# A change to a kernel

A Trainium2 kernel in raw Bass. Each change is traced through the code before it is run; then its result is given, and at the end why.

## The inputs

From the reference program:

~~~python
D_MODEL = 1024
BATCH = 1
SEQ = 1024
DEPTH = 1
GRID_W = 64
CTX_LEN = 256
D_RWKV = 512
D_CONV = 512
RWKV_HEAD = 64
RWKV_HEADS = D_RWKV // RWKV_HEAD
CONV_WIDTH = 3
LORA_W = 64
LORA_A = 64
LORA_G = 128
N_EXPERTS = 16
EC_CAPACITY = 2
D_EXPERT = 1024
NORM_EPS = 1e-6
GN_EPS = 64e-5
RWKV_COLS = 3 * D_RWKV + LORA_W + LORA_A + LORA_G
CONV_COLS = 3 * D_CONV
D_IN = RWKV_COLS + CONV_COLS
HEAD_DIM = 64
A_HEADS = D_MODEL // (2 * HEAD_DIM)
A_KV_HEADS = max(1, A_HEADS // 4)
A_WINDOW = 128
B_HEADS = D_MODEL // (2 * HEAD_DIM)
B_PATTERNS = ((128, 1), (512, 4), (2048, 16))
BLOCK = 128
ROPE_THETA = 10000.0
EPS = 1e-6
NEG = -1e30
A_WIDTH = A_HEADS * HEAD_DIM
A_KV_WIDTH = A_KV_HEADS * HEAD_DIM
B_WIDTH = B_HEADS * HEAD_DIM
MIX_WIDTH = A_WIDTH + B_WIDTH
IN_SPLITS = (A_WIDTH, A_KV_WIDTH, A_KV_WIDTH, A_WIDTH, B_WIDTH, B_WIDTH, B_WIDTH, B_WIDTH)
IN_WIDTH = sum(IN_SPLITS)
_drawn_inputs = setup_inputs
def setup_inputs(seed=0):
    out = dict(first_inputs(seed))
    for name, value in second_inputs(seed + 1).items():
        if name != "x":
            out[name + "_2"] = value
    return out
def setup_inputs(seed=0):
    import zlib
    import numpy as np
    out = dict(_drawn_inputs(seed))
    spreads = {}
    factors = {'c_ctx': 3.86,
     'norm1_g': 5.147,
     'norm2_g': 8.0,
     'w_lora_up': 22.987,
     'a0': 2.817,
     'k_k': 24.163,
     'k_a': 5.674,
     'gn_g': 64.0,
     'gn_b': 64.0,
     'final_g': 2.77,
     'norm_gain_2': 3.054,
     'q_norm_a_2': 8.0,
     'k_norm_a_2': 8.0,
     'sinks_a_2': 200.0,
     'q_norm_b_2': 8.0,
     'k_norm_b_2': 8.0}
    for name, (base, spread) in spreads.items():
        noise = np.random.default_rng([zlib.crc32(name.encode()), seed]).standard_normal(out[name].shape)
        drawn = base * np.exp(spread * noise) if base else spread * noise
        out[name] = __import__('jax').numpy.asarray(drawn.astype(out[name].dtype))
    for name, factor in factors.items():
        out[name] = (out[name] * factor).astype(out[name].dtype)
    return out
~~~

## The kernel

This version passes the check below. Parts that the changes do not touch are left out, as marked.

~~~python
from contextlib import ExitStack
import numpy as np
import concourse.bass as bass
from concourse import mybir
F32 = mybir.dt.float32
F32R = mybir.dt.float32r
U32 = mybir.dt.uint32
ALU = mybir.AluOpType
ACT = mybir.ActivationFunctionType
AX = mybir.AxisListType.X
P = 128
D = 1024
KT = D // P
T = 1024
TT = T // P
# ... lines 16 to 20 left out
NCH = TA // C
NCC = TC // C
HD = 64
HP = 4
NRW = 14
NE = 16
CAP = 128
SECOND = 32
# ... lines 29 to 63 left out
def _rope_tables():
    half = HD // 2
# ... lines 66 to 70 left out
CL = 4
# ... lines 72 to 86 left out
NCONST = CONSTS.shape[1]
# ... lines 88 to 95 left out
ROWS2 = [("c", 8), ("c_ctx", 8), ("norm_gain_2", 8)]
class Chain:
    def __init__(self, eng, sem):
        self.eng, self.sem, self.n = eng, sem, 0
    def __call__(self, ins):
        self.n += 1
        ins.then_inc(self.sem, 1)
# ... lines 103 to 110 stand in the diff
    def new(self, name):
        self.held.append(self.nc.alloc_semaphore(name=name))
        return self.held[-1]
# ... lines 114 to 117 left out
def sems(nc, signals, *names):
    return [signals.new(n) for n in names]
def ring_sems(nc, signals, name, n):
    return [signals.new(f"{name}{i}") for i in range(n)]
def phase_project(nc, g, ctx0):
    NB = 4
    NX = TA // P
    WR, SR, RR, MR = 2, 3, 4, 2
# ... lines 126 to 138 left out
    FIRST = order.index(("rw", 8))
    turns = {FIRST + 2 + j: j for j in range(HP)}
    BLOCKS_OF = (range(0, 4), range(4, 8), range(8, 10))
    with ExitStack() as ctx:
# ... lines 143 to 147 left out
        sq = rest[:, 0, :]
        part = rest[:, 1, :].rearrange("p (r n) -> p r n", r=2)
        three = sb(nc, ctx, "x_rows", [P, 3, D])
        ss = sb(nc, ctx, "x_ss", [P, NX])
        rs = sb(nc, ctx, "x_rs", [P, NX])
# ... lines 153 to 155 left out
        wh = sb(nc, ctx, "w_in_hi", [P, SR, KT, P], F32R)
        wl = sb(nc, ctx, "w_in_lo", [P, SR, KT, P], F32R)
# ... lines 158 to 173 left out
        x_in = ring_sems(nc, ctx0, "pj_x_in", NX)
# ... lines 175 to 184 left out
        x_v = g.i["x"].rearrange("a (t p) d -> (a t) p d", p=P)
# ... lines 186 to 246 left out
        def _(act):
            at = sum(k for _, k in ROWS2)
            for n, name in enumerate(("w0", "a0", "k_a")):
                for d in range(2):
                    for half in range(2):
                        row = at + 8 * n + HP * half
                        flat = g.i[name][0] if name == "k_a" else g.i[name][0, d]
# ... lines 254 to 280 left out
            for k in range(KT):
                for lo, hi, j in COLS:
                    last = act.activation(hTh[:, k, lo:hi], xT[:, k, lo:hi], ACT.Identity, scale=a1[:, k, j:j + 1], bias=g.mod[:, k, j:j + 1])
# ... lines 284 to 525 left out
def phase_wkv(nc, g, ctx0):
# ... lines 527 to 530 left out
    W = HP * C
# ... lines 532 to 592 left out
        zeroed, halved, fade_done, chain_v, chain_a, chain_p = sems(
            nc, ctx0, "wk_zeroed", "wk_halved", "wk_faded", "wk_chain", "wk_chain_a", "wk_chain_p")
# ... lines 595 to 1061 left out
def phase_heads_out(nc, g, ctx0, blocks):
# ... lines 1063 to 1065 left out
    NBANK, RING = 6, 4
    NB = len(blocks)
    ROWS_OF = {4: 0, 5: 1, 10: 0, 11: 1}
    kinds = (["mean"] * NP_ + ["var"] + (["a0", "a1"] * HP + ["gate"] * HP) * 2 + ["wide", "bonus"] * NP_)
    seq, seen = {}, {}
    for q, kind in enumerate(kinds):
# ... lines 1072 to 1077 left out
        gt = sb(nc, ctx, "gate_t", [P, HP, T])
        sq = gt
# ... lines 1080 to 1087 left out
        w_in = ring_sems(nc, ctx0, "ada_in_second", RING)
# ... lines 1089 to 1094 left out
        free = ring_sems(nc, ctx0, "ho_bank_free", NBANK)
# ... lines 1096 to 1335 left out
def phase_mix_out(nc, g, ctx0):
    with ExitStack() as ctx:
        wraw, g1, w_in = g.wraw, g.g1, g.w_out_in
        wh = sb(nc, ctx, "w_out_hi", [P, KT, D], F32R)
        wl = sb(nc, ctx, "w_out_lo", [P, KT, D], F32R)
# ... lines 1341 to 1344 left out
        sq = sb(nc, ctx, "x1_sq", [P, D])
        ss = sb(nc, ctx, "x1_ss", [P, TT])
        rs = sb(nc, ctx, "x1_rs", [P, TT])
        xn = sb(nc, ctx, "x1n", [P, 2, D])
# ... lines 1349 to 1352 left out
        w_hi, w_lo, m_hi, m_lo, rw_in, chain_v, chain_a, first_lo = sems(
            nc, ctx0, "mo_w_hi", "mo_w_lo", "mo_mix_hi", "mo_mix_lo", "mo_router_in", "mo_chain", "mo_chain_a", "mo_first_lo")
        x_in = ring_sems(nc, ctx0, "mo_x_in", 2)
        st1 = ring_sems(nc, ctx0, "mo_x1_out", 2)
        stn = ring_sems(nc, ctx0, "mo_xn_out", 2)
        prod, x1_ok, sumsq, xn_ok, turned, h2_ok, logit, ex_ok, shifted, aff_ok, aff_t = sems(
# ... lines 1359 to 1361 left out
        x_v = g.i["x"].rearrange("a (t p) d -> (a t) p d", p=P)
# ... lines 1363 to 1395 left out
        def _(pe):
# ... lines 1397 to 1433 left out
            for t in range(TT):
                lo, rows = (t, NE) if t < TT // 2 else (t - 2, SECOND + NE)
# ... lines 1436 to 1439 left out
        def _(act):
# ... lines 1441 to 1453 left out
            for t in range(TT):
# ... lines 1455 to 1463 left out
                for k in range(KT):
                    last = act.activation(h2[:, t % 2, k, :], g.ps[4 + k // 4][:, (k % 4) * P:(k % 4 + 1) * P], ACT.Identity,
# ... lines 1466 to 1470 left out
        def _(dve):
            step = Chain(dve, chain_v)
            for q, k in enumerate(FROM):
                if q < 2:
                    at, rows = ((4, g.bT), (0, g.yT))[q]
                    dve.wait_ge(m_hi, q + 1)
                    dve.tensor_tensor(ml[:, 0, at:at + 4, :], rows[:, :, 0:P], mh[:, 0, at:at + 4, :], ALU.subtract).then_inc(first_lo, 1)
                dve.wait_ge(w_hi, q + 1)
                dve.tensor_tensor(wl[:, k, :], wraw[:, q % 3, :], wh[:, k, :], ALU.subtract).then_inc(w_lo, 1)
            step(dve.tensor_scalar(g.a2[:, :], g.mod[:, 32:40, 0], 1.0, None, ALU.add))
            step(dve.tensor_tensor(g.a2[:, :], g.a2[:, :], g.p("norm2_g"), ALU.mult))
            for t in range(TT):
                dve.wait_ge(prod, t + 1)
                dve.wait_ge(x_in[t % 2], 16 * (t // 2 + 1))
# ... lines 1485 to 1487 left out
                for h in range(2):
                    w = slice(h * 512, (h + 1) * 512)
                    last = dve.tensor_tensor(x1[:, t % 2, w], g.ps[2 * (t % 2) + h][:, :], g1[:, w], ALU.mult)
# ... lines 1491 to 1493 left out
                if t >= 2:
                    dve.wait_ge(turned, t - 1)
                step(dve.reciprocal(rs[:, t:t + 1], rs[:, t:t + 1]))
                dve.tensor_scalar(xn[:, t % 2, :], x1[:, t % 2, :], rs[:, t:t + 1], None, ALU.mult).then_inc(xn_ok, 1)
# ... lines 1498 to 1502 left out
            dve.tensor_tensor(aff[:, :, :], lg, wide(mx[:, :]), ALU.subtract).then_inc(shifted, 1)
# ... lines 1504 to 1508 left out
            dve.tensor_copy(g.affT[0:SECOND, :], g.ps[1][0:SECOND, :])
            step(dve.tensor_copy(g.affT[SECOND:SECOND + NE, :], g.ps[1][SECOND:SECOND + NE, :]))
            dve.tensor_copy(g.affT[0:NE, :], g.ps[0][0:NE, :])
def phase_experts(nc, g, ctx0):
    RING, RH = 6, 6
    PARTS = 4
    PART = KT // PARTS
    loads = []
    for e in range(NE):
        loads += [(kind, e, h) for kind in ("gate", "up") for h in range(PARTS)]
        if e >= 1:
            loads += [("down", e - 1, h) for h in range(PARTS)]
# ... lines 1521 to 1527 stand in the diff
        xsT = sb(nc, ctx, "xsT", [P, KT, P])
        xsl = sb(nc, ctx, "xsT_lo", [P, KT, P], F32R)
        xsh = sb(nc, ctx, "xsT_hi", [P, KT, P], F32R)
        sg = sb(nc, ctx, "sg", [P, D])
        hid = sb(nc, ctx, "hid", [P, D])
        hidh = sb(nc, ctx, "hidT_hi", [P, KT, P], F32R)
        hidl = sb(nc, ctx, "hidT_lo", [P, KT, P], F32R)
        o = sb(nc, ctx, "exp_out", [P, 2, D])
        vals = sb(nc, ctx, "vals", [SECOND + NE, CAP])
        idx = sb(nc, ctx, "idx", [SECOND + NE, CAP], U32)
        idxf = sb(nc, ctx, "idxf", [SECOND + NE, CAP])
        halves = sb(nc, ctx, "top_halves", [P, 2, 2, NE])
        taken = sb(nc, ctx, "top_taken", [P, NE])
        offset = sb(nc, ctx, "top_offset", [P, NE])
        w_in = ring_sems(nc, ctx0, "ex_w_in", RING)
        x_in = ring_sems(nc, ctx0, "ex_x_in", 2)
        (w_read, hi_ok, lo_ok, xs_t, xs_put, xs_hi, xs_ok, sig, gs, hid_ok, hid_t, hid_hi, hidT_ok, o_ok, added, top, top_t, later, flipped, picked, chain_v) = sems(
# ... lines 1545 to 1547 left out
        block = ctx.enter_context(nc.Block())
        def after(kind, e):
            return place[kind, e, PARTS - 1] + 1
        src = {"gate": g.i["exp_w_gate"], "up": g.i["exp_w_up"], "down": g.i["exp_w_down"]}
        tasks = {}
        for e in range(NE):
            tasks[after("gate", e)] = ("gate", e)
            tasks[after("up", e)] = ("up", e)
            tasks[after("down", e)] = ("down", e)
        @block.sync
        def _(sp):
# ... lines 1559 to 1565 stand in the diff
                if e >= 2:
                    pool.wait_ge(xs_t, e - 1)
# ... lines 1568 to 1574 stand in the diff
            for e in range(NE):
                if e + 2 < NE:
                    gather(e + 2)
                pool.wait_ge(o_ok, e + 1)
                if e >= 1:
                    pool.wait_ge(added, 16 * e)
                pool.indirect_dma_start(g.moe, bass.IndirectOffsetOnAxis(ap=g.idxT[:, e:e + 1], axis=0), o[:, e % 2, :], None,
                                        compute_op=ALU.add).then_inc(added, 16)
            pool.wait_ge(added, 16 * NE)
        @block.tensor
        def _(pe):
            def turn_xs(e):
                pe.wait_ge(x_in[e % 2], 16 * (e // 2 + 1))
# ... lines 1588 to 1601 left out
            def product(kind, e, bank, lhs_hi, lhs_lo):
                for h in range(PARTS):
                    n = place[kind, e, h]
                    pe.wait_ge(lo_ok, n + 1)
# ... lines 1606 to 1613 left out
            rows = SECOND + NE
            pe.transpose(g.ps[7][:, 0:rows], vals[:, :], g.c("ident")[0:rows, 0:rows])
            pe.transpose(g.ps[7][:, rows:2 * rows], idxf[:, :], g.c("ident")[0:rows, 0:rows]).then_inc(top_t, 1)
# ... lines 1617 to 1620 left out
            for e in range(NE + 1):
# ... lines 1622 to 1627 left out
                if e + 1 < NE:
# ... lines 1629 to 1635 left out
                if e < NE:
                    turn_hid(e)
        @block.scalar
        def _(act):
            def split(n):
                act.wait_ge(w_in[n % RING], 16 * (n // RING + 1))
# ... lines 1642 to 1648 stand in the diff
                for k in range(KT):
                    last = act.activation(xsT[:, k, :], g.ps[k // 4][:, (k % 4) * P:(k % 4 + 1) * P], ACT.Identity,
                                          scale=g.a2[:, k:k + 1], bias=g.mod[:, 24 + k, 0:1])
                last.then_inc(xs_put, 1)
                act.wait_ge(xs_put, e + 1)
                act.activation(xsh[:, :, :], xsT[:, :, :], ACT.Copy).then_inc(xs_hi, 1)
            for n in range(RH):
                split(n)
            put_xs(0)
            for n in range(1, len(loads) + 1):
                kind, e = tasks.get(n, ("", 0))
                if kind == "gate":
# ... lines 1661 to 1664 left out
                    act.activation(sg[:, 512:D], g.ps[3][:, :], ACT.Sigmoid).then_inc(sig, 1)
                if kind == "up" and e + 1 < NE:
                    put_xs(e + 1)
                turned = 0 if (kind, e) == ("up", 0) else e + 1 if kind == "down" and e + 1 < NE else -1
                if turned >= 0:
                    act.wait_ge(hid_t, turned + 1)
                    for q in range(2):
                        last = act.activation(hidh[:, 4 * q:4 * q + 4, :].rearrange("p k t -> p (k t)"), g.ps[q][:, :], ACT.Copy)
                    last.then_inc(hid_hi, 1)
                if n + RH - 1 < len(loads):
                    split(n + RH - 1)
        @block.vector
        def _(dve):
            step = Chain(dve, chain_v)
            def split(n):
# ... lines 1680 to 1686 stand in the diff
            def split_hid(e):
                dve.wait_ge(hid_hi, e + 1)
                for q in range(2):
                    last = dve.tensor_tensor(hidl[:, 4 * q:4 * q + 4, :].rearrange("p k t -> p (k t)"), g.ps[q][:, :],
                                             hidh[:, 4 * q:4 * q + 4, :].rearrange("p k t -> p (k t)"), ALU.subtract)
                last.then_inc(hidT_ok, 1)
            for r in range(CAP // 8):
                v = vals[:, 8 * r:8 * r + 8]
                step(dve.max(v, g.affT[:, :]))
                step(dve.max_index(idx[:, 8 * r:8 * r + 8], v, g.affT[:, :]))
                step(dve.match_replace(g.affT[:, :], v, g.affT[:, :], -1.0))
            dve.tensor_copy(idxf[:, :], idx[:, :]).then_inc(top, 1)
            dve.wait_ge(top_t, 1)
            turned = g.ps[7][:, 0:2 * (SECOND + NE)].rearrange("p (a n) -> p a n", a=2)
            dve.tensor_copy(halves[:, 1], turned[:, :, SECOND:SECOND + NE]).then_inc(later, 1)
            step(dve.tensor_copy(halves[:, 0], turned[:, :, 0:NE]))
# ... lines 1703 to 1711 left out
            dve.wait_ge(lo_ok, RH)
            for n in range(1, len(loads) + 1):
# ... lines 1714 to 1721 left out
                if kind == "up":
                    dve.wait_ge(gs, 2 * e + 2)
                    dve.wait_ge(w_read, n)
                    for q in range(2):
                        s = slice(q * 512, (q + 1) * 512)
                        last = dve.tensor_tensor(hid[:, s], hid[:, s], g.ps[4 + q][:, :], ALU.mult)
                    last.then_inc(hid_ok, 1)
                    if e + 1 < NE:
                        split_xs(e + 1)
                if kind == "down":
                    dve.wait_ge(w_read, n)
                    if e >= 2:
                        dve.wait_ge(added, 16 * (e - 1))
                    for q in range(2):
                        s = slice(q * 512, (q + 1) * 512)
                        last = dve.scalar_tensor_tensor(o[:, e % 2, s], g.ps[6 + q][:, :], g.valsT[:, e:e + 1], g.g2[:, s], ALU.mult, ALU.mult)
                    last.then_inc(o_ok, 1)
                turned = 0 if (kind, e) == ("up", 0) else e + 1 if kind == "down" and e + 1 < NE else -1
# ... lines 1740 to 1745 left out
AH, AKV, BH = 8, 2, 8
def phase_second_project(nc, g, ctx0):
    NB = len(BLOCKS)
    HT = TT // 2
    tiles = [(n, half * HT + t) for half in range(2) for n in range(NB) for t in range(HT)]
    pieces = [(half * NB + n, k) for half in range(2) for n in range(NB) for k in range(KT)]
    WR, SR = 4, 14
# ... lines 1753 to 1755 left out
    with ExitStack() as ctx:
        hTh = sb(nc, ctx, "h3_hi", [P, HT, KT, P], F32R)
        hTl = sb(nc, ctx, "h3_lo", [P, HT, KT, P], F32R)
        wh = sb(nc, ctx, "w2_hi", [P, SR, 512], F32R)
# ... lines 1760 to 1769 stand in the diff
        fg = g.kaT[:, 0:2, free]
# ... lines 1771 to 1787 stand in the diff
        (tab_in, gain_in, prod, squared, hroot, hsum, taken, rot, rturned, rput, chain_v, sig_ok) = sems(
            nc, ctx0, "sp_tab_in", "sp_gain_in", "sp_prod", "sp_squared", "sp_hroot", "sp_hsum", "sp_taken", "sp_rot",
            "sp_rturned", "sp_rput", "sp_chain", "sp_sig")
# ... lines 1791 to 1796 stand in the diff
        rots = [(n, t) for n, t in tiles if BLOCKS[n][2] in ROT]
        rot_no = {x: i for i, x in enumerate(rots)}
        gates = [(n, t) for n, t in tiles if BLOCKS[n][2] in ("ga", "gb")]
# ... lines 1800 to 1803 left out
        def wait_lo(eng, q):
            if q < KT and q % 2:
                eng.wait_ge(w_lo_first, q // 2 + 1)
            else:
                eng.wait_ge(w_lo, q // 2 + 1 if q < KT else q - KT // 2 + 1)
# ... lines 1809 to 1813 left out
                else:
                    eng.wait_ge(prod, HT * (blk + 1))
# ... lines 1816 to 1835 stand in the diff
                    sp.dma_start(rope[:, :, :, :], g.i["rope"].rearrange("p (t q c) -> p t q c", t=TT, q=4)).then_inc(tab_in, 16)
                    for i, name in enumerate(("q_norm_a_2", "k_norm_a_2", "q_norm_b_2", "k_norm_b_2")):
                        sp.dma_start(gains[:, i, :], g.i[name].to_broadcast([P, HD])).then_inc(gain_in, 16)
            sp.dma_start(g.window[:, :], g.i["bias"][:, FAR + 2 * P:FAR + 4 * P]).then_inc(g.win_in, 16)
            sp.dma_start(g.sinks[:, :], g.i["sinks_a_2"].to_broadcast([P, AH])).then_inc(g.win_in, 16)
        @block.gpsimd
        def _(pool):
            def load_h(t):
                pool.wait_ge(h_out, 32 * (t - HT + 1))
                pool.wait_ge(prod, HT * (NB - 1) + t - HT + 1)
                for part, dst in ((0, hTh), (1, hTl)):
# ... lines 1847 to 1857 stand in the diff
                    pool.dma_start(g.h3[part, t - HT], src[:, :, :].bitcast(F32).rearrange("p k t -> p (k t)")).then_inc(h_out, 16)
            for q, (blk, k) in enumerate(pieces):
                if q < KT and q % 2:
                    continue
                pool.wait_ge(w_hi, q + 1)
                wait_slot(pool, q)
                pool.tensor_tensor(wl[:, q % SR, 0:width(q)], w[:, q % WR, 0:width(q)], wh[:, q % SR, 0:width(q)], ALU.subtract).then_inc(w_lo, 1)
# ... lines 1865 to 1880 left out
        def _(pe):
# ... lines 1882 to 1890 left out
            def turn_rows(t):
                pe.wait_ge(scaled, t + 1)
                if t >= 1:
                    pe.wait_ge(h_lo, t)
# ... lines 1895 to 1897 left out
                mm.then_inc(turned, 1)
            turn_rows(0)
            for m, (n, t) in enumerate(tiles):
                blk, cols = m // HT, BLOCKS[n][1]
                if m < HT:
                    pe.wait_ge(h_lo, t + 1)
# ... lines 1904 to 1907 left out
                for k in range(KT):
# ... lines 1909 to 1911 left out
                    for p, (lhs, rhs) in enumerate(((hTl, wh), (hTh, wl), (hTh, wh))):
# ... lines 1913 to 1925 left out
                if m - 1 in LATER:
                    turn_rows(LATER[m - 1])
# ... lines 1928 to 1934 stand in the diff
                n, t = gates[i]
                act.wait_ge(taken, tiles.index((n, t)) + 1)
                half = t // HT
# ... lines 1938 to 1947 stand in the diff
            def high(t):
                act.wait_ge(turned, t + 1)
                if t > HT:
                    act.wait_ge(h_out, 32 * (t - HT))
                for i in range(2):
                    last = act.activation(parts_of(t)[0][:, 4 * i:4 * i + 4, :], g.ps[6 + i][:, :].rearrange("p (k t) -> p k t", t=P), ACT.Copy)
                last.then_inc(h_hi, 1)
            def store(i):
# ... lines 1956 to 1959 left out
                dst = {"qa": g.qaT, "kva": g.kaT, "qb": g.qbT, "kb": g.kbT}[kind]
                to, turned_tile = dst[:, :, t * P:(t + 1) * P], g.ps[4 + i % 2][:, 0:k * P].rearrange("p (k t) -> p k t", k=k)
                if kind == "qb":
                    to, turned_tile = to.rearrange("p k (r i) -> p k r i", r=CL), turned_tile.rearrange("p k (i r) -> p k r i", r=CL)
                act.activation(to, turned_tile, ACT.Copy).then_inc(rput, 1)
            root.n = 1
            act.activation(rs[:, 0, 0:1], g.c("eps"), ACT.Sqrt).then_inc(chain_a, 1)
# ... lines 1967 to 1986 left out
            for m, (n, t) in enumerate(tiles):
# ... lines 1988 to 1990 left out
                if kind in gain_of:
# ... lines 1992 to 1995 left out
                    act.activation(sq[:, 0:wide], bank[:, 0:wide], ACT.Square).then_inc(squared, 1)
                    act.wait_ge(hsum, i + 1)
                    act.activation(hrs[:, 0:wide // HD], hss[:, 0:wide // HD], ACT.Sqrt, scale=1.0 / HD, bias=g.c("eps")).then_inc(hroot, 1)
                elif kind in ("ga", "gb"):
# ... lines 2000 to 2005 stand in the diff
                if m == HT * NB:
                    for i in range(HT):
                        act.wait_ge(x2_out[i], 32)
# ... lines 2009 to 2021 left out
        def _(dve):
            step = Chain(dve, chain_v)
# ... lines 2024 to 2034 stand in the diff
                    hi, lo = (h[:, 4 * i:4 * i + 4, :] for h in parts_of(t))
                    last = dve.tensor_tensor(lo, g.ps[6 + i][:, :].rearrange("p (k t) -> p k t", t=P), hi, ALU.subtract)
                last.then_inc(h_lo, 1)
# ... lines 2038 to 2047 stand in the diff
            low(0)
            second_norm(1)
# ... lines 2050 to 2062 left out
            for m, (n, t) in enumerate(tiles):
                kind, bank = BLOCKS[n][2], g.ps[m % 4]
                if m == HT * NB:
                    for i in range(HT):
                        dve.wait_ge(x2_out[i], 32)
                    dve.wait_ge(h_out, 32 * HT)
                if kind in gain_of:
# ... lines 2070 to 2073 left out
                    dve.tensor_reduce(hss[:, 0:nh], sq[:, 0:wide].rearrange("p (h d) -> p h d", d=HD), AX, ALU.add).then_inc(hsum, 1)
# ... lines 2075 to 2083 left out
                    dve.tensor_tensor(q, bank[:, 0:wide].rearrange("p (h d) -> p h d", d=HD),
                                      hrs[:, 0:nh].unsqueeze(2).to_broadcast([P, nh, HD]), ALU.mult).then_inc(taken, 1)
# ... lines 2086 to 2096 left out
                    half = HD // 2
                    for h in range(2):
                        last = dve.tensor_tensor(o[:, :, h * half:(h + 1) * half], o[:, :, h * half:(h + 1) * half],
                                                 q[:, :, (1 - h) * half:(2 - h) * half], ALU.add)
                    if kind == "kva":
                        step(last)
                        last = dve.tensor_copy(twice[:, :, 1], o)
# ... lines 2104 to 2116 left out
def phase_second_attend(nc, g, ctx0):
    pairs = [(0, hp, t) for hp in range(AH // 2) for t in range(TT)] + [(1, hp, t) for t in range(TT) for hp in range(BH // 2)]
    NPAIR = len(pairs)
    CP = P // CL
    with ExitStack() as ctx:
# ... lines 2122 to 2152 left out
        def _(sp):
# ... lines 2154 to 2157 left out
            for t in range(TT - 2):
                rows = slice(t % CL * CP, t % CL * CP + CP)
# ... lines 2160 to 2164 left out
        def _(pe):
            def score(p):
# ... lines 2167 to 2171 left out
                for r in range(CL if f else 0):
                    for side in range(2):
                        half = slice(64 * side, 64 * side + 64)
# ... lines 2175 to 2177 left out
                for side in range(2):
                    half = slice(64 * side, 64 * side + 64)
# ... lines 2180 to 2230 left out
        def _(act):
            act.wait_ge(sunk, 1)
            def expo(i):
# ... lines 2234 to 2238 left out
                src = scores(i) if b else sa[:, t % 2, 2 * hp + i % 2, (2 * P - n):2 * P + 1]
                act.activation(pr[:, i % 4, 0:n + 1 - b], src, ACT.Exp, scale=-1.0, bias=m[:, i % 4:i % 4 + 1],
                               accum_out=l[:, i % 8:i % 8 + 1]).then_inc(exped, 1)
            def copy(i):
# ... lines 2243 to 2246 left out
                act.activation(pT[:, i % 4, 0:n, :].rearrange("p k t -> p (k t)"), g.ps[4 + i % 2][:, 0:n * P], ACT.Copy).then_inc(pcopied, 1)
# ... lines 2248 to 2254 left out
        def _(dve):
# ... lines 2256 to 2258 left out
            for q in range(2):
                last = dve.tensor_copy(sa[:, q, :, 2 * P], nsink[:, :])
            last.then_inc(sunk, 1)
            def soft(i):
                b, hp, t = pairs[i // 2]
                side = i % 2
# ... lines 2265 to 2272 left out
                first = 3.0e38 if b else nsink[:, 2 * hp + side:2 * hp + side + 1]
                dve.tensor_tensor_reduce(scores(i), score_bank(i)[:, 0:n], table, -1.0,
                                         first, ALU.add, ALU.min, m[:, i % 4:i % 4 + 1]).then_inc(maxed, 1)
# ... lines 2276 to 2296 left out
                if p >= 2:
                    finish(p - 2)
def phase_second_out(nc, g, ctx0):
# ... lines 2300 to 2306 stand in the diff
        wraw, w_in = g.wraw2, g.w_out2_in
        x_in = ring_sems(nc, ctx0, "so_x_in", 3)
        w_hi, w_lo, m_hi, m_lo, prod, ok, first_lo = sems(
            nc, ctx0, "so_w_hi", "so_w_lo", "so_mix_hi", "so_mix_lo", "so_prod", "so_ok", "so_first_lo")
        block = ctx.enter_context(nc.Block())
        out_v = g.out[0].rearrange("(t p) d -> t p d", p=P)
        @block.sync
        def _(sp):
            for k in range(3, KT):
                sp.wait_ge(w_lo, k - 2)
                sp.dma_start(wraw[:, k % 3, :], g.i["w_out_2"][0, k * P:(k + 1) * P, :]).then_inc(w_in[k % 3], 16)
            def store(t):
                sp.wait_ge(ok, t + 1)
                sp.dma_start(out_v[t], xin[:, t % 3, :]).then_inc(g.out_done[t % 3], 16)
            for t in range(TT):
                if t >= 3:
                    sp.wait_ge(g.out_done[t % 3], 16 * (t // 3))
                sp.dma_start(xin[:, t % 3, :], g.x2_rows[t]).then_inc(x_in[t % 3], 16)
# ... lines 2325 to 2331 left out
        def _(pe):
            for t in range(TT):
                pe.wait_ge(m_lo, t) if t else pe.wait_ge(first_lo, 1)
                if t >= 2:
                    pe.wait_ge(ok, t - 1)
# ... lines 2337 to 2345 left out
        def _(pool):
            for t in range(1, TT):
# ... lines 2348 to 2350 left out
                pool.tensor_tensor(ml[:, t % 2, :, :], g.mixT[:, :, t * P:(t + 1) * P], mh[:, t % 2, :, :], ALU.subtract).then_inc(m_lo, 1)
        @block.scalar
        def _(act):
            def split(t):
                if t >= 2:
                    act.wait_ge(prod, t - 1)
                act.activation(mh[:, t % 2, :, :], g.mixT[:, :, t * P:(t + 1) * P], ACT.Copy).then_inc(m_hi, 1)
            split(0)
            for k in range(KT):
                if k == 3:
                    split(1)
                act.wait_ge(w_in[k % 3], 16 * (k // 3 + 1))
                act.activation(wh[:, k, :], wraw[:, k % 3, :], ACT.Copy).then_inc(w_hi, 1)
# ... lines 2364 to 2366 left out
        def _(dve):
            dve.wait_ge(m_hi, 1)
            dve.tensor_tensor(ml[:, 0, :, :], g.mixT[:, :, 0:P], mh[:, 0, :, :], ALU.subtract).then_inc(first_lo, 1)
            for k in range(KT):
                dve.wait_ge(w_hi, k + 1)
                dve.tensor_tensor(wl[:, k, :], wraw[:, k % 3, :], wh[:, k, :], ALU.subtract).then_inc(w_lo, 1)
            for t in range(TT):
                dve.wait_ge(prod, t + 1)
                dve.wait_ge(x_in[t % 3], 16 * (t // 3 + 1))
                for h in range(2):
                    w = slice(h * 512, (h + 1) * 512)
                    last = dve.tensor_tensor(xin[:, t % 3, w], xin[:, t % 3, w], g.ps[2 * (t % 2) + h][:, :], ALU.add)
# ... lines 2379 to 2388 stand in the diff
            with ExitStack() as early:
                sb(nc, early, "first_vb", [P, TT // 2, BH * HD])
                g.hh = sb(nc, early, "later_hi", [P, KT, P], F32R)
                g.hl = sb(nc, early, "later_lo", [P, KT, P], F32R)
            g.vb = sb(nc, heads, "vb", [P, TT, BH * HD])
            g.window = sb(nc, heads, "window_bias", [P, 2 * P])
            g.sinks = sb(nc, heads, "sinks_sb", [P, AH])
            (g.win_in,) = sems(nc, signals, "at_window_in")
            phase_second_project(nc, g, signals)
            g.wraw2 = sb(nc, heads, "w_out2_raw", [P, 3, D])
# ... lines 2399 to 2401 left out
def build(nc, args, out):
# ... lines 2403 to 2410 left out
    g.moe = nc.dram_tensor("moe_rows", [T, D], F32).ap()
    x2 = nc.dram_tensor("x2_rows", [T, D], F32).ap()
    g.x2_rows = x2.rearrange("(t p) d -> t p d", p=P)
    def flat(name):
# ... lines 2415 to 2420 left out
    g.flat = flat
    with ExitStack() as ctx:
# ... lines 2423 to 2430 left out
        g.valsT = sb(nc, ctx, "valsT", [P, NE])
        g.idxT = sb(nc, ctx, "idxT", [P, NE], U32)
# ... lines 2433 to 2439 left out
            return g.pcol[:, at:at + n]
        def unit(n):
# ... lines 2442 to 2453 stand in the diff
                g.bT = sb(nc, mid, "bT", [P, 4, T])
                g.lora = sb(nc, mid, "lora", [P, TA])
                g.xg = sb(nc, mid, "xg", [P, T])
                phase_project(nc, g, signals)
                g.yT = sb(nc, mid, "yT", [P, HP, T])
                phase_wkv(nc, g, signals)
                signals.clear()
                g.g1 = sb(nc, mid, "g1_row", [P, D])
                g.wraw = sb(nc, mid, "w_out_raw", [P, 3, D])
                g.w_out_in = ring_sems(nc, signals, "mo_w_in", 3)
# ... lines 2464 to 2469 stand in the diff
_INS = ['x', 'c', 'ctx', 'c_ctx', 'ada_w', 'ada_b', 'norm1_g', 'norm2_g', 'w_in', 'shift_mu', 'w0', 'w_lora_up', 'a0',
        'a_lora_up', 'k_k', 'k_a', 'r_k', 'g_lora_up', 'gn_g', 'gn_b', 'conv_w', 'w_out', 'router_w', 'exp_w_gate',
        'exp_w_up', 'exp_w_down', 'final_g', 'norm_gain_2', 'w_in_2', 'q_norm_a_2', 'k_norm_a_2', 'sinks_a_2',
        'q_norm_b_2', 'k_norm_b_2', 'w_out_2']
def kernel(**inputs):
# ... lines 2475 to 2478 left out
    for name in _INS:
        a = np.ascontiguousarray(inputs[name])
        arrays[f"in_{name}_dram"] = a
        args[name] = nc.dram_tensor(f"in_{name}_dram", a.shape, mybir.dt.from_np(a.dtype), kind="ExternalInput").ap()
    for name, a in (("consts", CONSTS), ("rope", _rope_tables()), ("bias", _bias_tables())):
# ... lines 2484 to 2489 left out
~~~

## The check

Each version is built for the chip and then run in the instruction-level simulator with its race detector on. The run must end, and the outputs must be finite and agree with the reference within bounds. A version can fail by a data race, a semaphore race, a deadlock, NaN or inf, wrong values, a read of memory that it has not written, or a refusal by the build. The simulator fills memory that was never written with NaN and refuses most reads of bytes that still belong to an earlier tile. The race detector takes semaphore waits and drains, with what follows from them, as order. Queue order serves between TensorE's matmuls and transposes, except in the row-tile case below; on another engine it does not order a compute instruction's write after an earlier compute instruction's read, whatever the distance. It also counts as data races, when nothing orders them, two engines on one PSUM bank and 32-partition quadrant, reads included; two matmuls from different row tiles of one tiling mode into one bank and quadrant; and two Pool instructions in which different Q7 cores both read or both write the same 16 partitions, the cores being counted from each operand's start partition. A wait on an engine's compute instruction covers its earlier compute instructions. Most reads of SBUF or PSUM bytes last written under another tensor's name are refused, padding included.

## Change 1, to the kernel above

~~~diff
--- before.py
+++ after.py
@@ -103,8 +103,8 @@
         self.eng.wait_ge(self.sem, self.n)
 class Shared:
     pass
-def sb(nc, ctx, name, shape, dt=F32):
-    return ctx.enter_context(nc.sbuf_tensor(name, shape, dt))
+def sb(nc, ctx, name, shape, dt=F32, side=None):
+    return ctx.enter_context(nc.sbuf_tensor(name, shape, dt, side=side))
 class Signals:
     def __init__(self, nc):
         self.nc, self.held = nc, []
@@ -1521,7 +1521,8 @@
     loads += [("down", NE - 1, h) for h in range(PARTS)]
     place = {x: n for n, x in enumerate(loads)}
     with ExitStack() as ctx:
-        w = sb(nc, ctx, "exp_w", [P, RING, PART, D])
+        last_slot = sb(nc, ctx, "exp_w", [P, PART, D])
+        w = [g.mixT[:, PART * r:PART * r + PART, :] for r in range(4)] + [g.kaT[:, :, :], last_slot[:, :, :]]
         wl = sb(nc, ctx, "exp_w_lo", [P, RH, PART, D], F32R)
         wh = sb(nc, ctx, "exp_w_hi", [P, RH, PART, D], F32R)
         xs = sb(nc, ctx, "xs", [P, 2, D])
@@ -1559,7 +1560,15 @@
             for n, (kind, e, h) in enumerate(loads):
                 if n >= RING:
                     sp.wait_ge(lo_ok, n - RING + 1)
-                sp.dma_start(w[:, n % RING, :, :], src[kind][0, e].rearrange("(k p) n -> p k n", p=P)[:, h * PART:(h + 1) * PART, :]).then_inc(w_in[n % RING], 16)
+                sp.dma_start(w[n % RING], src[kind][0, e].rearrange("(k p) n -> p k n", p=P)[:, h * PART:(h + 1) * PART, :]).then_inc(w_in[n % RING], 16)
+            first = g.mixT[:, :, :].rearrange("p t n -> p (t n)")
+            sp.wait_ge(lo_ok, len(loads))
+            for q in range(4):
+                sp.dma_start(first[:, 2560 + 512 * q:3072 + 512 * q], g.i["w_in_2"][0, q * P:(q + 1) * P, 0:512]).then_inc(g.early_w[q], 16)
+            sp.dma_start(first[:, 4608:5632], g.i["norm_gain_2"].to_broadcast([P, D])).then_inc(g.early_gain, 16)
+            sp.dma_start(g.kaT[:, :, T // 2:T], g.i["final_g"].rearrange("(b a n) -> b a n", b=1, a=2).to_broadcast([P, 2, 512])).then_inc(g.early_final, 16)
+            sp.wait_ge(added, 16 * NE)
+            sp.dma_start(first[:, 1536:2560], g.moe[0:P, :]).then_inc(g.early_x, 16)
         @block.gpsimd
         def _(pool):
             def gather(e):
@@ -1568,7 +1577,7 @@
                 pool.indirect_dma_start(xs[:, e % 2, :], None, g.xn_rows, bass.IndirectOffsetOnAxis(ap=g.idxT[:, e:e + 1], axis=0)).then_inc(x_in[e % 2], 16)
             for n in range(RH):
                 pool.wait_ge(hi_ok, n + 1)
-                pool.tensor_tensor(wl[:, n, :, :], w[:, n, :, :], wh[:, n, :, :], ALU.subtract).then_inc(lo_ok, 1)
+                pool.tensor_tensor(wl[:, n, :, :], w[n], wh[:, n, :, :], ALU.subtract).then_inc(lo_ok, 1)
             pool.wait_ge(picked, 1)
             gather(0)
             gather(1)
@@ -1642,7 +1651,7 @@
                 if n >= RH:
                     act.wait_ge(w_read, n - RH + 1)
                 for k in range(PART):
-                    last = act.activation(wh[:, n % RH, k, :], w[:, n % RING, k, :], ACT.Copy)
+                    last = act.activation(wh[:, n % RH, k, :], w[n % RING][:, k, :], ACT.Copy)
                 last.then_inc(hi_ok, 1)
             def put_xs(e):
                 act.wait_ge(xs_t, e + 1)
@@ -1680,7 +1689,7 @@
                 dve.wait_ge(hi_ok, n + 1)
                 if n >= RH:
                     dve.wait_ge(w_read, n - RH + 1)
-                dve.tensor_tensor(wl[:, n % RH, :, :], w[:, n % RING, :, :], wh[:, n % RH, :, :], ALU.subtract).then_inc(lo_ok, 1)
+                dve.tensor_tensor(wl[:, n % RH, :, :], w[n % RING], wh[:, n % RH, :, :], ALU.subtract).then_inc(lo_ok, 1)
             def split_xs(e):
                 dve.wait_ge(xs_hi, e + 1)
                 dve.tensor_tensor(xsl[:, :, :], xsT[:, :, :], xsh[:, :, :], ALU.subtract).then_inc(xs_ok, 1)
@@ -1760,10 +1769,15 @@
         wl = sb(nc, ctx, "w2_lo", [P, SR, 512], F32R)
         hss = sb(nc, ctx, "h_ss", [P, 8])
         hrs = sb(nc, ctx, "h_rs", [P, 8])
-        A, B = (g.mixT[:, 4 * i:4 * i + 4, :].rearrange("p t n -> p (t n)") for i in range(2))
-        w = A[:, 0:WR * 512].rearrange("p (r n) -> p r n", r=WR)
-        gt = A[:, WR * 512:(WR + 2) * 512].rearrange("p (r n) -> p r n", r=2)
-        ng = A[:, (WR + 2) * 512:(WR + 4) * 512].rearrange("p (a n) -> p a n", a=2)
+        flat = g.mixT[:, :, :].rearrange("p t n -> p (t n)")
+        sq, qn = flat[:, 0:512], flat[:, 512:1024]
+        turns = flat[:, 1024:1536].rearrange("p (t a d) -> p t a d", t=HT, a=2)
+        first_x = flat[:, 1536:2560].rearrange("p (a n) -> p a n", a=2)
+        gt = flat[:, 1536:2560].rearrange("p (r n) -> p r n", r=2)
+        w = flat[:, 2560:4608].rearrange("p (r n) -> p r n", r=WR)
+        ng = flat[:, 4608:5632].rearrange("p (a n) -> p a n", a=2)
+        rope = flat[:, 5632:6656].rearrange("p (t q c) -> p t q c", t=TT, q=4)
+        qr = flat[:, 6656:8192].rearrange("p (r n) -> p r n", r=3)
         free = slice(T // 2, T)
         x = [g.qaT[:, 0:2, free], g.qaT[:, 2:4, free], g.qbT[:, 0:2, free], g.qbT[:, 2:4, free]]
         xn = [g.kbT[:, 0:2, free], g.kbT[:, 2:4, free]]
@@ -1771,17 +1785,12 @@
         gains = sb(nc, ctx, "norm_gains", [P, 4, HD])
         ss = sb(nc, ctx, "cb_ss", [P, 2, TT])
         rs = sb(nc, ctx, "cb_rs", [P, 2, TT])
-        rope = B[:, 0:1024].rearrange("p (t q c) -> p t q c", t=TT, q=4)
-        turns = B[:, 1024:1536].rearrange("p (t a d) -> p t a d", t=HT, a=2)
-        sq = B[:, 1536:2048]
-        qn = B[:, 2048:2560]
-        qr = B[:, 2560:4096].rearrange("p (r n) -> p r n", r=3)
         h_in = ring_sems(nc, ctx0, "sp_h_in", HT)
         x_in = ring_sems(nc, ctx0, "cb_x_in", HT)
         x_later = ring_sems(nc, ctx0, "cb_x_later_in", HT)
         x2_out = ring_sems(nc, ctx0, "cb_x2_stored", HT)
-        final_in, norm_in, h_out, rooted, ok, rooted2, scaled, turned, h_hi, h_lo, chain_a = sems(
-            nc, ctx0, "cb_final_g_in", "cb_norm_gain_in", "cb_h_stored", "cb_rooted", "cb_x2", "cb_rooted2", "cb_scaled", "cb_turned", "cb_h_hi",
+        h_out, rooted, ok, rooted2, scaled, turned, h_hi, h_lo, chain_a = sems(
+            nc, ctx0, "cb_h_stored", "cb_rooted", "cb_x2", "cb_rooted2", "cb_scaled", "cb_turned", "cb_h_hi",
             "cb_h_lo", "cb_chain_a")
         w_in = ring_sems(nc, ctx0, "sp_w_in", WR)
         w_hi, w_lo, w_lo_first, released = sems(nc, ctx0, "sp_w_hi", "sp_w_lo", "sp_w_lo_first", "sp_w_read")
@@ -1791,6 +1800,8 @@
         block = ctx.enter_context(nc.Block())
         x_v = g.moe.rearrange("(t p) (a n) -> t p a n", p=P, a=2)
         x2_v = g.x2_rows.rearrange("t p (a n) -> t p a n", a=2)
+        def rows(t):
+            return x[t % HT] if t else first_x
         def parts_of(t):
             return (hTh[:, t], hTl[:, t]) if t < HT else (g.hh[:, :, :], g.hl[:, :, :])
         ROT = ("qa", "kva", "qb", "kb")
@@ -1816,20 +1827,17 @@
         @block.sync
         def _(sp):
             def load_rows(t):
-                sp.dma_start(x[t], x_v[t]).then_inc(x_in[t], 16)
-            load_rows(0)
+                sp.dma_start(rows(t), x_v[t]).then_inc(x_in[t], 16)
             for q, (blk, k) in enumerate(pieces):
-                if q == 1:
-                    sp.dma_start(fg, g.i["final_g"].rearrange("(b a n) -> b a n", b=1, a=2).to_broadcast([P, 2, 512])).then_inc(final_in, 16)
-                if q == 2:
+                if q < WR:
+                    continue
+                if q == WR:
                     load_rows(1)
-                    sp.dma_start(ng, g.i["norm_gain_2"].rearrange("b (a n) -> b a n", a=2).to_broadcast([P, 2, 512])).then_inc(norm_in, 16)
                 if q == 6:
                     load_rows(2)
                 if q == KT:
                     load_rows(3)
-                if q >= WR:
-                    wait_lo(sp, q - WR)
+                wait_lo(sp, q - WR)
                 at = BLOCKS[blk % NB][0]
                 sp.dma_start(w[:, q % WR, 0:width(q)], g.i["w_in_2"][0, k * P:(k + 1) * P, at:at + width(q)]).then_inc(w_in[q % WR], 16)
                 if q == KT:
@@ -1847,11 +1855,11 @@
                     pool.dma_start(dst[:, t % HT, :, :].rearrange("p k t -> p (k t)"), g.h3[part, t - HT]).then_inc(h_in[t % HT], 16)
             def store_x2(t):
                 pool.wait_ge(ok, t + 1)
-                pool.dma_start(x2_v[t], x[t % HT]).then_inc(x2_out[t % HT], 16)
+                pool.dma_start(x2_v[t], rows(t)).then_inc(x2_out[t % HT], 16)
             def load_x(t):
                 pool.wait_ge(x2_out[t % HT], 16)
                 pool.wait_ge(scaled, t - HT + 1)
-                pool.dma_start(x[t % HT], x_v[t]).then_inc(x_later[t % HT], 16)
+                pool.dma_start(rows(t), x_v[t]).then_inc(x_later[t % HT], 16)
             def store_h(t):
                 pool.wait_ge(h_lo, t + 1)
                 for part, src in ((0, g.hh), (1, g.hl)):
@@ -1928,7 +1936,7 @@
         @block.scalar
         def _(act):
             def split(q):
-                act.wait_ge(w_in[q % WR], 16 * (q // WR + 1))
+                act.wait_ge(w_in[q % WR], 16 * (q // WR)) if q >= WR else act.wait_ge(g.early_w[q], 16)
                 wait_slot(act, q)
                 act.activation(wh[:, q % SR, 0:width(q)], w[:, q % WR, 0:width(q)], ACT.Copy).then_inc(w_hi, 1)
             def store_gate(i):
@@ -1938,10 +1946,15 @@
                 act.dma_start(g.gates[t % HT + (0 if BLOCKS[n][2] == "ga" else 4)][:, half * 512:(half + 1) * 512],
                               gt[:, i % 2, :]).then_inc(g.gates_out[i % 2], 16)
             def root(t, j):
-                act.wait_ge(ok, t + 1) if j else act.wait_ge((x_in if t < HT else x_later)[t % HT], 16)
+                if j:
+                    act.wait_ge(ok, t + 1)
+                elif t == 0:
+                    act.wait_ge(g.early_x, 16)
+                else:
+                    act.wait_ge((x_in if t < HT else x_later)[t % HT], 16)
                 if not j and t >= 2:
                     act.wait_ge(turned, t - 1)
-                act.activation(xn[t % 2], x[t % HT], ACT.Square, accum_out=ss[:, j, t:t + 1]).then_inc(chain_a, 1)
+                act.activation(xn[t % 2], rows(t), ACT.Square, accum_out=ss[:, j, t:t + 1]).then_inc(chain_a, 1)
                 root.n += 1
                 act.wait_ge(chain_a, root.n)
                 act.activation(rs[:, j, t:t + 1], ss[:, j, t:t + 1], ACT.Sqrt, scale=1.0 / D, bias=g.c("eps")).then_inc(rooted2 if j else rooted, 1)
@@ -2000,6 +2013,9 @@
                     i = gate_no[n, t]
                     if i >= 2:
                         act.wait_ge(g.gates_out[i % 2], 16 * (i // 2))
+                    if i == 0:
+                        act.wait_ge(x2_out[0], 16)
+                        act.wait_ge(scaled, 1)
                     act.activation(gt[:, i % 2, :], bank[:, :], ACT.Sigmoid).then_inc(sig_ok, 1)
                 if m >= 1 and tiles[m - 1] in gate_no:
                     store_gate(gate_no[tiles[m - 1]])
@@ -2024,11 +2040,11 @@
             def final_norm(t):
                 dve.wait_ge(rooted, t + 1)
                 step(dve.reciprocal(rs[:, 0, t:t + 1], rs[:, 0, t:t + 1]))
-                dve.scalar_tensor_tensor(x[t % HT], x[t % HT], rs[:, 0, t:t + 1], fg, ALU.mult, ALU.mult).then_inc(ok, 1)
+                dve.scalar_tensor_tensor(rows(t), rows(t), rs[:, 0, t:t + 1], fg, ALU.mult, ALU.mult).then_inc(ok, 1)
             def second_norm(t):
                 dve.wait_ge(rooted2, t + 1)
                 step(dve.reciprocal(rs[:, 1, t:t + 1], rs[:, 1, t:t + 1]))
-                dve.scalar_tensor_tensor(xn[t % 2], x[t % HT], rs[:, 1, t:t + 1], ng, ALU.mult, ALU.mult).then_inc(scaled, 1)
+                dve.scalar_tensor_tensor(xn[t % 2], rows(t), rs[:, 1, t:t + 1], ng, ALU.mult, ALU.mult).then_inc(scaled, 1)
             def low(t):
                 dve.wait_ge(h_hi, t + 1)
                 for i in range(2):
@@ -2038,10 +2054,10 @@
             def first_low(q):
                 dve.wait_ge(w_hi, q + 1)
                 dve.tensor_tensor(wl[:, q, 0:width(q)], w[:, q % WR, 0:width(q)], wh[:, q, 0:width(q)], ALU.subtract).then_inc(w_lo_first, 1)
-            dve.wait_ge(final_in, 16)
+            dve.wait_ge(g.early_final, 16)
             final_norm(0)
             first_low(1)
-            dve.wait_ge(norm_in, 16)
+            dve.wait_ge(g.early_gain, 16)
             second_norm(0)
             final_norm(1)
             first_low(3)
@@ -2300,7 +2316,7 @@
     with ExitStack() as ctx:
         wh = sb(nc, ctx, "w_out2_hi", [P, KT, D], F32R)
         wl = sb(nc, ctx, "w_out2_lo", [P, KT, D], F32R)
-        sb(nc, ctx, "w_out2_raw_kept", [P, 26 * P + AH + 3 * D])
+        sb(nc, ctx, "w_out2_raw_kept", [P, 10 * P + AH + 3 * D])
         mh = sb(nc, ctx, "mix2_hi", [P, 2, KT, P], F32R)
         ml = sb(nc, ctx, "mix2_lo", [P, 2, KT, P], F32R)
         xin = sb(nc, ctx, "x2_again", [P, 3, D])
@@ -2379,10 +2395,8 @@
                 last.then_inc(ok, 1)
 def phase_second(nc, g, signals):
     with ExitStack() as ctx:
-        g.mixT = sb(nc, ctx, "mixT", [P, KT, T])
         with ExitStack() as heads:
             g.qaT = sb(nc, heads, "qaT", [P, 4, T])
-            g.kaT = sb(nc, heads, "kaT", [P, AKV, T])
             g.qbT = sb(nc, heads, "qbT", [P, 4, T])
             g.kbT = sb(nc, heads, "kbT", [P, 4, T])
             g.va = sb(nc, heads, "va", [P, TT, AKV * HD])
@@ -2442,12 +2456,14 @@
             return g.pcol2[:, 24 + 8 * n:32 + 8 * n]
         g.c, g.p, g.unit = c, p, unit
         lasting = Signals(nc)
+        g.early_w = ring_sems(nc, lasting, "early_w_in", 4)
+        g.early_x, g.early_gain, g.early_final = sems(nc, lasting, "early_x_in", "early_norm_gain_in", "early_final_g_in")
         g.gates_out = ring_sems(nc, lasting, "gates_stored", 2)
         g.out_done = ring_sems(nc, lasting, "out_done", 3)
         signals = Signals(nc)
         with ExitStack() as first:
-            g.g2 = sb(nc, first, "g2_row", [P, D])
-            g.affT = sb(nc, first, "affT", [SECOND + NE, T // 2])
+            g.g2 = sb(nc, first, "g2_row", [P, D], side="right")
+            g.affT = sb(nc, first, "affT", [SECOND + NE, T // 2], side="right")
             g.lora_up = g.g2[:, :].rearrange("p (d n) -> p d n", d=2)
             (g.up_in,) = sems(nc, signals, "wk_up_in")
             with ExitStack() as mid:
@@ -2464,6 +2480,8 @@
                 phase_heads_out(nc, g, signals, range(4, 12))
                 phase_mix_out(nc, g, signals)
             signals.clear()
+            g.mixT = sb(nc, ctx, "mixT", [P, KT, T])
+            g.kaT = sb(nc, ctx, "kaT", [P, AKV, T])
             phase_experts(nc, g, signals)
         signals.clear()
         phase_second(nc, g, signals)
~~~

### Trace

1. Hunks in order.
- `sb` takes `side`.
- Experts: `w` becomes six views, four of `mixT`, `kaT`, and `last_slot`.
- `sp` in experts gains seven early loads (w, gain, final_g, x) on `early_*` semaphores.
- The pool, act and dve index forms of `w` change.
- Second project: `mixT` is laid out anew; `first_x` overlies `gt`; `rows(t)` replaces `x[t % HT]`.
- Second project: `final_in` and `norm_in` go; sp skips q<4; act's `w_in` counts shift; the first gate gains two waits.
- `w_out2_raw_kept` shrinks from 26P to 10P.
- `mixT` and `kaT` move to the outer `ctx`, before experts; `g2` and `affT` go to the right side.

2. Do the ring shapes hold? PARTS=4 and KT=8, so PART=2. `g.mixT[:, PART * r:PART * r + PART, :]` for r=0..3 covers rows 0..7 as four [P,2,1024] views. `kaT` is [P, AKV=2, 1024] and `last_slot` is [P,2,1024]. That makes RING=6 views, equal in shape to `wl[:, n, :, :]`. AKV is a module name bound before any call.

3. Space in experts: the old `exp_w` was 48 KiB. Now it is 32 + 8 + 8 = 48 KiB, and `g2` and `affT` keep their sizes. The sum is unchanged. With `mid` closed before `mixT` is entered, and `first` holding only right-side tensors, each side is freed in stack order. How `side=None` is handled is not printed.

4. Padding: is `w_out2_raw` still covered? In floats, heads before `wraw2` now hold qaT 4096, qbT 4096, kbT 4096, va 1024, vb 4096, window 256 and sinks 8, which is 17672. The output phase places wh+wl = 16384 from the same start. The difference is 1288 = 10·128+8, and then 3·D covers wraw2. With kaT in heads the old difference was 3336 = 26·128+8, so the count agrees with the passing constant. `mh` starts after wraw2, as before.

5. Could the early weight loads overwrite weights still being read? There are 16·12 = 192 loads. `sp.wait_ge(lo_ok, len(loads))` needs 192: six increments from pool (n=0..5) and 186 from dve. Each follows `hi_ok`, hence act's reads and act's wait on `w_in`. Every reader and every earlier DMA into these slots is therefore ordered. dve starts its increments after `dve.wait_ge(lo_ok, RH)`. The race is closed by that wait on 192.

6. Early x: `sp.wait_ge(added, 16 * NE)` asks 256. Pool waits `added` 16e before each scatter, so the adds are serial and 256 means that all have landed. `g.moe[0:P, :]` is then final for tile 0. The target 1536:2560 lies in slots 0 and 1, already freed by step 5. sp blocks nobody here, so no cycle arises.

7. Do the early targets match the second phase's views? w is 2560:4608, four runs of 512, equal to `2560 + 512 * q`. ng is 4608:5632. fg is `g.kaT[:, 0:2, free]`, and the load fills `g.kaT[:, :, T // 2:T]`. first_x is 1536:2560. All have the same tensor names, so no foreign-name read appears. Other views: sq 0:512, qn 512:1024, turns 1024:1536 (4·2·64), rope 5632:6656, qr 6656:8192. Only gt overlaps first_x. The early columns are 0:512; IN_SPLITS starts with A_WIDTH=512 but the first entry of `BLOCKS` is left out.

8. Semaphore counts. act split(0..3) waits `early_w[q]` 16. split(4) waits `w_in[0]` ≥ 16·1, and sp's first increment of `w_in[0]` comes from q=4. split(8) waits 32, the second. sp at q=4 runs `wait_lo(sp, 0)`, that is w_lo ≥ 1, met by pool's q=0 subtract; q=5 waits `w_lo_first` ≥ 1, from `first_low(1)`. Slot reuse stays ordered. The early semaphores belong to `lasting`, so `signals.clear()` between the phases does not touch them.

9. Readers of early data: root(0,0) waits `g.early_x`; dve's final_norm(0) waits `rooted`, which follows it. fg waits `early_final`; ng waits `early_gain` before second_norm(0). Pool and `first_low` read w after `w_hi`. The removed `load_rows(0)` incremented `x_in[0]`, and the only wait on it, t=0 in root, now goes to `early_x`. No waiter is orphaned among the printed lines.

10. rows(0)=first_x, rows(4)=x[0], and the others are as before. `load_x(4)` waits `x2_out[0]` ≥ 16 and writes x[0], which nothing read earlier in this phase. store_x2(0) and store_x2(4) still bring `x2_out[0]` to 32, which act and dve await at m == HT*NB before the free halves are overwritten. `x_later[0]` gets its 16.

11. Can gt be overwritten while first_x is live? Its users are root(0,0) and root(0,1) (act), final_norm(0), second_norm(0) and pool's store. At i==0 act waits `x2_out[0]` 16, which covers ok and the store, and `scaled` 1, which covers second_norm. The Pool queue's order is not needed. Both act Squares are followed by a `chain_a` wait. gt[1] is written later by act, after these same waits. Could 16 be met by store_x2(4)'s increments? That store needs x(4), whose load waits for 16 first, so only store 0 can supply it.

12. Could that new act wait deadlock? A gate tile's PE work needs pool's subtracts for its block, so pool is already past those pieces. Pool's call of store_x2(0) is in lines left out; its inputs (ok≥1) need only act's early roots and dve's opening `final_norm(0)`. Nothing printed makes store_x2(0) wait on a gate tile.

13. Operands: no engine or memory changes for compute, all start at partition 0, and no PSUM use alters. `norm_gain_2` was rearranged as "b (a n)", so it is two-dimensional and `to_broadcast([P, D])` is legal, as with `sinks_a_2`. DMA shapes: [P,2,512] against kaT's half, and [P,1024] against flat; they agree.

14. The forecast is a pass. The riskiest new access is the first gate's sigmoid into the bytes of first_x. It is closed by `act.wait_ge(x2_out[0], 16)` with `act.wait_ge(scaled, 1)`. The early writes into expert slots are closed by the wait on 192. What remains open is the unseen first entry of `BLOCKS`, the unseen place of store_x2(0), and the two-sided allocation.

Verdict before the run: it passes the check (chance of passing: 83 in 100).

### Result

The version passed the check. It also gave the right result on a Trainium2 chip.

## Why change 1 passed

A near version read memory that it had not written, or went out of bounds:

~~~text
RuntimeError: Attempt to read data for sbuf tensor mixT (id: 123) accessed memory that's potentially conflicting with
  - exp_w (line 107, 
~~~

From that version to this one (the hunks that bear on the fault; 8 others are left out):

~~~diff
--- before.py
+++ after.py
@@ -104,6 +104,6 @@
 class Shared:
     pass
-def sb(nc, ctx, name, shape, dt=F32):
-    return ctx.enter_context(nc.sbuf_tensor(name, shape, dt))
+def sb(nc, ctx, name, shape, dt=F32, side=None):
+    return ctx.enter_context(nc.sbuf_tensor(name, shape, dt, side=side))
 class Signals:
     def __init__(self, nc):
@@ -1522,5 +1522,6 @@
     place = {x: n for n, x in enumerate(loads)}
     with ExitStack() as ctx:
-        w = sb(nc, ctx, "exp_w", [P, RING, PART, D])
+        last_slot = sb(nc, ctx, "exp_w", [P, PART, D])
+        w = [g.mixT[:, PART * r:PART * r + PART, :] for r in range(4)] + [g.kaT[:, :, :], last_slot[:, :, :]]
         wl = sb(nc, ctx, "exp_w_lo", [P, RH, PART, D], F32R)
         wh = sb(nc, ctx, "exp_w_hi", [P, RH, PART, D], F32R)
@@ -1560,20 +1561,13 @@
                 if n >= RING:
                     sp.wait_ge(lo_ok, n - RING + 1)
-                sp.dma_start(w[:, n % RING, :, :], src[kind][0, e].rearrange("(k p) n -> p k n", p=P)[:, h * PART:(h + 1) * PART, :]).then_inc(w_in[n % RING], 16)
-            def slot(t, r):
-                return t[:, r].rearrange("p k n -> p (k n)")
-            last = len(loads)
-            first = w[:, 0:2].rearrange("p r k n -> p (r k n)")
-            sp.wait_ge(lo_ok, last)
+                sp.dma_start(w[n % RING], src[kind][0, e].rearrange("(k p) n -> p k n", p=P)[:, h * PART:(h + 1) * PART, :]).then_inc(w_in[n % RING], 16)
+            first = g.mixT[:, :, :].rearrange("p t n -> p (t n)")
+            sp.wait_ge(lo_ok, len(loads))
             for q in range(4):
-                sp.dma_start(first[:, 1024 + 512 * q:1536 + 512 * q], g.i["w_in_2"][0, q * P:(q + 1) * P, 0:512]).then_inc(g.early_w[q], 16)
-            sp.dma_start(first[:, 3072:4096], g.i["norm_gain_2"].to_broadcast([P, D])).then_inc(g.early_gain, 16)
-            final_g = g.i["final_g"].rearrange("(b n) -> b n", b=1)
-            for half, dst in ((0, slot(w, 3)[:, 1024:1536]), (1, slot(w, 4)[:, 0:512])):
-                sp.dma_start(dst, final_g[:, half * 512:(half + 1) * 512].to_broadcast([P, 512])).then_inc(g.early_final, 16)
+                sp.dma_start(first[:, 2560 + 512 * q:3072 + 512 * q], g.i["w_in_2"][0, q * P:(q + 1) * P, 0:512]).then_inc(g.early_w[q], 16)
+            sp.dma_start(first[:, 4608:5632], g.i["norm_gain_2"].to_broadcast([P, D])).then_inc(g.early_gain, 16)
+            sp.dma_start(g.kaT[:, :, T // 2:T], g.i["final_g"].rearrange("(b a n) -> b a n", b=1, a=2).to_broadcast([P, 2, 512])).then_inc(g.early_final, 16)
             sp.wait_ge(added, 16 * NE)
-            sp.dma_start(first[:, 0:1024], g.moe[0:P, :]).then_inc(g.early_x[0], 16)
-            for half, dst in ((0, slot(w, 4)[:, 1024:1536]), (1, slot(w, 5)[:, 0:512])):
-                sp.dma_start(dst, g.moe[P:2 * P, half * 512:(half + 1) * 512]).then_inc(g.early_x[1], 16)
+            sp.dma_start(first[:, 1536:2560], g.moe[0:P, :]).then_inc(g.early_x, 16)
         @block.gpsimd
         def _(pool):
@@ -2400,7 +2396,5 @@
 def phase_second(nc, g, signals):
     with ExitStack() as ctx:
-        g.mixT = sb(nc, ctx, "mixT", [P, KT, T])
         with ExitStack() as heads:
-            g.kaT = sb(nc, heads, "kaT", [P, AKV, T])
             g.qaT = sb(nc, heads, "qaT", [P, 4, T])
             g.qbT = sb(nc, heads, "qbT", [P, 4, T])
@@ -2464,12 +2458,11 @@
         lasting = Signals(nc)
         g.early_w = ring_sems(nc, lasting, "early_w_in", 4)
-        g.early_x = ring_sems(nc, lasting, "early_x_in", 2)
-        g.early_gain, g.early_final = sems(nc, lasting, "early_norm_gain_in", "early_final_g_in")
+        g.early_x, g.early_gain, g.early_final = sems(nc, lasting, "early_x_in", "early_norm_gain_in", "early_final_g_in")
         g.gates_out = ring_sems(nc, lasting, "gates_stored", 2)
         g.out_done = ring_sems(nc, lasting, "out_done", 3)
         signals = Signals(nc)
         with ExitStack() as first:
-            g.g2 = sb(nc, first, "g2_row", [P, D])
-            g.affT = sb(nc, first, "affT", [SECOND + NE, T // 2])
+            g.g2 = sb(nc, first, "g2_row", [P, D], side="right")
+            g.affT = sb(nc, first, "affT", [SECOND + NE, T // 2], side="right")
             g.lora_up = g.g2[:, :].rearrange("p (d n) -> p d n", d=2)
             (g.up_in,) = sems(nc, signals, "wk_up_in")
@@ -2488,4 +2481,6 @@
                 phase_mix_out(nc, g, signals)
             signals.clear()
+            g.mixT = sb(nc, ctx, "mixT", [P, KT, T])
+            g.kaT = sb(nc, ctx, "kaT", [P, AKV, T])
             phase_experts(nc, g, signals)
         signals.clear()
~~~

The easiest place to break was the handover of bytes from the expert phase to the second phase. The early loads of `w_in_2`, `norm_gain_2`, `final_g` and the first x rows into SBUF are issued before `phase_second` begins, and that phase waits for them on the `early_*` semaphores and reads them as `g.mixT` and `g.kaT`.

In the near version the loads were written through `w`, the tensor `exp_w`, while `g.mixT = sb(nc, ctx, "mixT", [P, KT, T])` was allocated later in `phase_second` over the same addresses. The run refused a read of `mixT` because its bytes still counted as `exp_w`'s. The rule is the check's: most reads of SBUF or PSUM bytes last written under another tensor's name are refused. The message names both tensors; the exact read is not named.

Here `mixT` and `kaT` are allocated before `phase_experts`, in the outer `ctx`, and the expert ring is made of views of them and `last_slot`. So `first = g.mixT[:, :, :]...` writes under the name that is later read. `side="right"` on `g2` and `affT` lets `first` close while the two tensors stay.

Order is kept by `sp.wait_ge(lo_ok, len(loads))` before the slots are overwritten, and by `act.wait_ge(x2_out[0], 16)` with `act.wait_ge(scaled, 1)` before `gt` covers `first_x`.

The trace in hindsight. Step 7 decided it: the early targets match the later views and "All have the same tensor names". Steps 5, 6 and 11 close the orderings; their counts hold: 16·12 = 192 loads, 6 + 186 increments, 16·16 = 256. Step 4's 17672 − 16384 = 1288 = 10·128 + 8 also holds.

Steps 7 and 12 leave left-out lines open, the first entry of `BLOCKS` and the place where `store_x2(0)` is called; step 3 leaves open how `side=None` is handled. The pass settles that the build accepts the two-sided allocation and that the wait on `x2_out[0]` does not hang. The right values make column 0 for the first block likely.

To carry over. When data is loaded in one phase for a later phase to read, check that the writer uses the same tensor object as the reader, that nothing else is written over those bytes before they are read, that every earlier user of those bytes is waited for, and that the reader waits for the load itself.
